# A change to a kernel

A Trainium2 kernel in Tile. Each change is traced through the code before it is run; then its result is given, and at the end why.

## The inputs

From the reference program:

~~~python
D_MODEL = 1024
BATCH = 1
SEQ = 512
DEPTH = 2
DEC_BATCH = 1
DEC_SEQ = 512
PAST_LEN = 128
HEAD_DIM = 64
ATTN_PATTERNS = ((128, 1), (512, 4), (2048, 16))
N_PATTERNS = len(ATTN_PATTERNS)
ATTN_HEADS_PER_GROUP = 4
N_ATTN_HEADS = N_PATTERNS * ATTN_HEADS_PER_GROUP
ATTN_WIDTH = N_ATTN_HEADS * HEAD_DIM
ATTN_OUT = ATTN_HEADS_PER_GROUP * HEAD_DIM
ALIBI_MAX_EXP = 8.0
HYENA_WIDTH = D_MODEL // 4
HYENA_BANDS = 16
HYENA_EMB = 2 * HYENA_BANDS + 1
HYENA_FFN = 64
HYENA_TARGET = 1e-2
HYENA_FAST_DECAY = 0.3
HYENA_SLOW_DECAY = 1.5
IN_PROJ_WIDTH = 3 * ATTN_WIDTH + 3 * HYENA_WIDTH
MIX_OUT_WIDTH = ATTN_OUT + HYENA_WIDTH
RWKV_HEAD = 64
RWKV_HEADS = D_MODEL // RWKV_HEAD
DECAY_LORA = max(32, int(round(1.8 * D_MODEL ** 0.5 / 32)) * 32)
AAA_LORA = max(32, int(round(1.8 * D_MODEL ** 0.5 / 32)) * 32)
GATE_LORA = max(32, int(round(0.6 * D_MODEL ** 0.8 / 32)) * 32)
D_FF = ((8 * D_MODEL) // 3 + 127) // 128 * 128
RMS_EPS = 1e-6
GN_EPS = 64e-5
~~~

The reference program's inputs, by name, type and shape:

~~~text
x_prompt: float32 [1, 512, 1024]
x_sample: float32 [1, 512, 1024]
c_prompt: float32 [1, 1024]
c_sample: float32 [1, 1024]
l0_ada_w: float32 [1024, 6144]
l0_ada_b: float32 [6144]
l0_norm1: float32 [1024]
l0_norm2: float32 [1024]
l0_w_in: float32 [1024, 3072]
l0_short_w: float32 [3, 768]
l0_short_b: float32 [768]
l0_filt_w1: float32 [33, 64]
l0_filt_b1: float32 [64]
l0_filt_w2: float32 [64, 64]
l0_filt_b2: float32 [64]
l0_filt_w3: float32 [64, 64]
l0_filt_b3: float32 [64]
l0_filt_w4: float32 [64, 512]
l0_filt_freq: float32 [64]
l0_filt_bias: float32 [256]
l0_w_out: float32 [512, 1024]
l0_ffn_up: float32 [1024, 5632]
l0_ffn_conv_w: float32 [3, 2816]
l0_ffn_conv_b: float32 [2816]
l0_ffn_down: float32 [2816, 1024]
l1_ada_w: float32 [1024, 6144]
l1_ada_b: float32 [6144]
l1_norm1: float32 [1024]
l1_norm2: float32 [1024]
l1_mu: float32 [6, 1024]
l1_w_r: float32 [1024, 1024]
l1_w_k: float32 [1024, 1024]
l1_w_v: float32 [1024, 1024]
l1_w_o: float32 [1024, 1024]
l1_w0: float32 [2, 1024]
l1_w1: float32 [2, 1024, 64]
l1_w2: float32 [2, 64, 1024]
l1_a0: float32 [2, 1024]
l1_a1: float32 [2, 1024, 64]
l1_a2: float32 [2, 64, 1024]
l1_g1: float32 [1024, 160]
l1_g2: float32 [160, 1024]
l1_k_k: float32 [1024]
l1_k_a: float32 [1024]
l1_r_k: float32 [16, 64]
l1_ln_w: float32 [1024]
l1_ln_b: float32 [1024]
l1_ffn_up: float32 [1024, 5632]
l1_ffn_conv_w: float32 [3, 2816]
l1_ffn_conv_b: float32 [2816]
l1_ffn_down: float32 [2816, 1024]
final_norm: float32 [1024]
~~~

## The kernel

This version passes the check below. Parts that the changes do not touch are left out, as marked.

~~~python
import itertools
import math
from contextlib import ExitStack
import concourse.bass as bass
import concourse.tile as tile
from concourse import mybir
F32 = mybir.dt.float32
F32R = mybir.dt.float32r
AF = mybir.ActivationFunctionType
ALU = mybir.AluOpType
AX = mybir.AxisListType
PSUM = bass.MemoryType.PSUM
DRAM = bass.MemoryType.DRAM
D = 1024
L = 512
NS = 2
T = NS * L
KC = D // 128
DFF = 2816
NF = DFF // 128
NIN = 24
LORA = 64
GL = 160
C = 32
GRAIN, BEHIND = 1, True
SPLIT, WAVE = 2, 8
PW = [25, 40, 463, 20, 380, 20, 1800, 95, 50, 25, 10, 240, 21, 10, 435]
NCH = L // C
NPAIR = NCH // 2
VEC = {}
def _vec_layout():
    at = 0
    for name, n in (("adab0", 48), ("adab1", 48), ("n1_0", 8), ("n2_0", 8), ("n1_1", 8), ("n2_1", 8), ("fin", 8),
                    ("sw", 18), ("sb", 6), ("fbias", 2), ("cw0", 66), ("cb0", 22), ("cw1", 66), ("cb1", 22),
                    ("mu", 48), ("w0", 16), ("a0", 16), ("kk", 8), ("ka", 8), ("rk", 8), ("lnw", 8), ("lnb", 8),
                    ("fb1", 1), ("fb2", 1), ("fb3", 1), ("freq", 1), ("fw", 8), ("rest", 1)):
        VEC[name] = at
        at += n
    return at
NV = _vec_layout()
class K:
    def __init__(self, tc, a, outs):
        self.tc, self.nc, self.a, self.o = tc, tc.nc, a, outs
        self.ctx = ExitStack()
        self.side = ["left", "right"]
        self.grain, self.behind, self.last = KC, False, None
    def pool(self, name, bufs=1, space=None, ctx=None, side=None):
        kw = {} if space is None else {"space": space}
        if side:
            kw["side"] = side
        return (ctx or self.ctx).enter_context(self.tc.tile_pool(name=name, bufs=bufs, **kw))
    def ps(self, name="ps"):
        pool = self.psm[self.cur] or self.psl or self.psd
        return pool.tile([128, 512], F32, tag="pd" if pool is self.psd else "ps", name=name)
    def v(self, name, i=0, n=1):
        return self.vecs[:, VEC[name] + i:VEC[name] + i + n]
    def after(self, ins, prev):
        self.tc.add_manual_dep(ins.ins, prev.ins.name, mybir.DependencyInfo(mybir.DependencyClass.NoSync,
                               mybir.DependencyReason.DATA), reason="psum group order")
    def mm(self, *a, **k):
        return self.nc.tensor.matmul(*a, **k)
    def tr(self, *a, **k):
        return self.nc.tensor.transpose(*a, **k)
    @staticmethod
    def weave(*gens):
        live = [[0.0, g] for g in gens]
        while live:
            e = min(live, key=lambda e: e[0])
            r = next(e[1], None)
            if r is None:
                live.remove(e)
            else:
                e[0] += r + 1e-3
                yield r
    def load_w(self, src, nk, m=128, rows=128):
        nc = self.nc
        pool = self.wq.get(self.cur, self.wp)
        n = nk * m
        raw = self.wp.tile([128, 1024], F32, tag="wraw", bufs=2, name="wraw")[:rows, :n]
        nc.scalar.dma_start(raw, src)
        hi, lo = [], []
        for o in range(0, n, 512):
            w = min(512, n - o)
            h = pool.tile([128, 512], F32R, tag="whi", bufs=3, name="whi")[:rows, :w]
            nc.scalar.copy(h, raw[:, o:o + w])
            for p in range(0, w, 512):
                w2 = min(512, w - p)
                l = pool.tile([128, 512], F32R, tag="wlo", bufs=3, name="wlo")[:rows, :w2]
                nc.gpsimd.tensor_tensor(l, raw[:, o + p:o + p + w2], h[:, p:p + w2].bitcast(F32), ALU.subtract)
                lo += [l[:, i:i + m] for i in range(0, w2, m)]
            hi += [h[:, i:i + m] for i in range(0, w, m)]
        return hi, lo
    def mm3(self, out, w, x, first, last):
        nc = self.nc
        self.mm(out, w[0], x[0], start=first, stop=False)
        self.mm(out, w[0], x[1], start=False, stop=False)
        self.last = self.mm(out, w[1], x[0], start=False, stop=last)
    def dense(self, src, nk, xs, evac, m=128, before=()):
        wh, wl = self.load_w(src, nk, m)
        ps = self.psd.tile([128, 512], F32, tag="pd", name="pd")
        for k in range(nk):
            self.mm3(ps[:m], (wh[k], wl[k]), xs(k), k == 0, k == nk - 1)
            if (k + 1) % self.grain == 0 and k + 1 < nk:
                yield self.grain * 648
        yield from before
        evac(ps[:m])
        yield (nk % self.grain or self.grain) * 648
    def split(self, pool, src, shape, tag, bufs, hi_act=True, lo_eng=None):
        nc = self.nc
        hi = pool.tile(shape, F32R, tag=tag + "h", bufs=bufs, name=tag + "h")
        lo = pool.tile(shape, F32R, tag=tag + "l", bufs=bufs, name=tag + "l")
        if hi_act:
            nc.scalar.copy(hi, src)
        else:
            nc.vector.tensor_copy(hi, src)
        (lo_eng or nc.vector).tensor_tensor(lo, src, hi.bitcast(F32), ALU.subtract)
        return hi, lo
    def setup(self):
# ... lines 119 to 121 left out
        self.psd = self.pool("psd", bufs=3, space=PSUM)
        self.dp = self.pool("dram", space=DRAM)
        cp = self.cp
        self.cT = cp.tile([128, KC, NS], F32, name="cT")
        nc.scalar.dma_start(self.cT, a["cT"])
        self.vecs = cp.tile([128, NV], F32, name="vecs")
        nc.scalar.dma_start(self.vecs, a["vecs"])
        self.ident = cp.tile([128, 128], F32, name="ident")
        nc.scalar.dma_start(self.ident, a["ident"])
        self.ones = cp.tile([128, 128], F32, name="ones")
        nc.vector.memset(self.ones, 1.0)
        self.mhalf = cp.tile([128, 8], F32, name="mhalf")
        nc.vector.memset(self.mhalf, -0.5)
        self.rc = [cp.tile([128, 4], F32, name=f"rc{s}") for s in range(NS)]
        self.c0 = ExitStack()
        self.sc = self.pool("sc", ctx=self.c0, side="right").tile([128, KC, 32], F32, name="sc")
        nc.vector.memset(self.sc, 0.0)
        self.stp = self.pool("st", ctx=self.c0, side="right")
        self.c1 = ExitStack()
        self.hf = self.pool("hf", ctx=self.c1, side="right")
        self.small = []
        for n, shape in (("feat", [33, 512]), ("filt_w1", [33, 64]), ("filt_w2", [64, 64]), ("filt_w3", [64, 64])):
            t = self.hf.tile(shape, F32, name=n)
            nc.scalar.dma_start(t, a[n])
            self.small.append(t)
        sg = cp.tile([128, KC, NS], F32, name="sg")
        nc.scalar.activation(sg, self.cT, AF.Sigmoid)
        nc.vector.tensor_tensor(self.sc[:, :, 0:NS], sg, self.cT, ALU.mult)
        self.ada = [cp.tile([128, 48, NS], F32, name=f"ada{l}") for l in range(2)]
        self.A, self.psm, self.psl, self.at, self.wq = {}, {}, None, {}, {}
        self.r = [cp.tile([128, L], F32, name=f"r{s}") for s in range(NS)]
        sd = lambda n, shape: self.dp.tile(shape, F32, name=n)
# ... lines 154 to 157 left out
    def xsrc(self, i, s):
        return self.a["xT"][:, :, s * L:s * L + L] if i == 0 else self.xd[i, s]
    def ada_params(self, l, order, side):
        nc = self.nc
        for g in order:
            with ExitStack() as ctx:
                ap = self.pool(f"ada{l}{g}", bufs=1, ctx=ctx, side=side)
                ps = self.ps()
                for k in range(KC):
                    w = ap.tile([128, 4, 512], F32, tag="adaw", bufs=3, name="adaw")
# ... lines 168 to 172 left out
                m = ap.tile([128, 512], F32, tag="adam", name="adam")
# ... lines 174 to 183 left out
    def mod_cols(self, l, which):
        nc = self.nc
        o = 24 * which
        if (l, which) not in self.A:
            A = self.cp.tile([128, KC, NS], F32, name=f"A{l}{which}")
            nv = self.v(f"n{which + 1}_{l}", 0, 8)
            for s in range(NS):
                nc.vector.scalar_tensor_tensor(A[:, :, s], self.ada[l][:, o + 8:o + 16, s], 1.0, nv, ALU.add, ALU.mult)
            self.A[l, which] = A
        return self.A[l, which], self.ada[l][:, o:o + 8]
    def load_x(self, pool, i, s):
        x = [pool.tile([128, L], F32, name=f"x{c}") for c in range(KC)]
        for c in range(KC):
            self.nc.sync.dma_start(x[c], self.xsrc(i, s)[:, c])
        return x
    def stat_add(self, s, c, x, sq):
        nc = self.nc
        if c == 0:
            nc.scalar.activation(self.r[s], x, AF.Square)
        else:
            t = sq()
            nc.scalar.activation(t, x, AF.Square)
            nc.vector.tensor_tensor(self.r[s], self.r[s], t, ALU.add)
    def stat_end(self, s):
        nc = self.nc
        yield 3000
        ps = self.psd.tile([128, 512], F32, tag="pd", name="pd")
# ... lines 211 to 218 left out
        ps = self.psd.tile([128, 512], F32, tag="pd", name="pd")
        self.mm(ps, self.ones, self.r[s], start=True, stop=True)
        nc.scalar.copy(self.r[s], ps)
        yield 4000
    def modnorm(self, l, which, s, x, tmp, pool=None, keep=None):
        nc = self.nc
        A, B = self.mod_cols(l, which)
        hs = {}
        for c in range(KC):
            t = tmp.tile([128, L], F32, tag="nt", bufs=2, name="nt")
            nc.vector.tensor_tensor(t, x[c], self.r[s], ALU.mult)
            h = t if keep is None else keep(c)
            nc.scalar.activation(h, t, AF.Identity, bias=B[:, c, s:s + 1], scale=A[:, c, s:s + 1])
            if keep is None:
                hs[c] = self.split(pool, t, [128, L], f"h{c}", 1, lo_eng=nc.gpsimd if c % 2 else None)
        return hs
    def residual(self, pool, src, dst, l, row, s, m, ps):
        nc = self.nc
        t = pool.tile([128, L], F32, tag="res", bufs=2, name="res")
        nc.sync.dma_start(t, src[:, m])
        nc.vector.scalar_tensor_tensor(t, ps, self.ada[l][:, row + m, s:s + 1], t, ALU.mult, ALU.add)
        nc.sync.dma_start(dst[:, m], t)
        self.stat_add(s, m, t, lambda: pool.tile([128, L], F32, tag="sq", name="sq"))
    def dwconv(self, t, ps, w, b):
        nc = self.nc
        nc.scalar.activation(t, ps, AF.Identity, bias=b, scale=w(1))
        nc.vector.scalar_tensor_tensor(t[:, 1:], ps[:, :L - 1], w(0), t[:, 1:], ALU.mult, ALU.add)
        nc.vector.scalar_tensor_tensor(t[:, :L - 1], ps[:, 1:], w(2), t[:, :L - 1], ALU.mult, ALU.add)
    def ffn(self, l, s, groups=(4, 4, 4, 4, 3, 3)):
        nc, a, side = self.nc, self.a, self.side[s]
        G0 = max(groups)
        with ExitStack() as ctx:
# ... lines 251 to 262 left out
            for G in groups:
                mids = []
                for j in range(j0, j0 + G):
                    act = tp.tile([128, L], F32, tag="fa", bufs=2, name="fa")
                    def evac_a(ps, j=j, act=act):
                        self.dwconv(act, ps, lambda i: self.v(f"cw{l}", i * NF + j), self.v(f"cb{l}", j))
                        nc.scalar.activation(act, act, AF.Gelu_apprx_tanh)
                    def evac_g(ps, j=j, act=act):
                        nc.vector.tensor_tensor(act, act, ps, ALU.mult)
                        mids.append(self.split(mp, act, [128, L], "mid", G0))
                    yield from self.dense(a[f"up{l}"][j], KC, xs, evac_a)
                    yield from self.dense(a[f"up{l}"][NF + j], KC, xs, evac_g)
                for m in range(KC):
                    def evac_d(ps, m=m):
                        nc.vector.scalar_tensor_tensor(x[m], ps, self.ada[l][:, 40 + m, s:s + 1], x[m], ALU.mult, ALU.add)
                        if j0 + G == NF:
                            if l == 0:
                                nc.sync.dma_start(self.xd[2, s][:, m], x[m])
                            self.stat_add(s, m, x[m], lambda: tp.tile([128, L], F32, tag="fa", bufs=2, name="sq"))
# ... lines 282 to 289 left out
    def perm(self, ap, g, b):
        if g == 0:
            return ap[:, b * 128:b * 128 + 128]
        return ap.rearrange("p (i r) -> p r i", r=4)[:, b]
    def unperm(self, ap, g):
        return ap if g == 0 else ap.rearrange("p (i r) -> p r i", r=4)
    def unperm_src(self, ap, g):
        return ap if g == 0 else ap.rearrange("p (r i) -> p r i", r=4)
    def hyena_filter(self):
        nc, a, tp = self.nc, self.a, self.hf
        dc = tp.tile([128, 4, 512], F32, name="dc")
        df = tp.tile([128, 4, 512], F32, name="df")
        w4 = tp.tile([64, 512], F32, name="w4")
        win = tp.tile([128, 4, 256], F32, name="win")
# ... lines 304 to 306 left out
        fb = tp.tile([64, 3], F32, name="fb")
# ... lines 308 to 312 left out
        c1 = 6.28125
        c2 = float(math.floor((two_pi - c1) * 2 ** 21) / 2 ** 21)
        c3 = two_pi - c1 - c2
        MAGIC = 12582912.0
        for i, w in enumerate((w1, w2, w3)):
            ps = self.ps()
            self.mm(ps[:64], w, h, start=True, stop=True)
            z = tp.tile([64, 512], F32, tag="fz", name="fz")
            nc.scalar.activation(z, ps[:64], AF.Identity, bias=fb[:, i:i + 1], scale=fq)
            n = tp.tile([64, 512], F32, tag="fn", name="fn")
# ... lines 323 to 327 left out
            h = tp.tile([64, 512], F32, tag="fh", name="fh")
# ... lines 329 to 331 left out
        P = tp.tile([128, 4, 256], F32, name="P")
        Q = tp.tile([128, 4, 256], F32, name="Q")
        hw = tp.tile([128, 4, 2, 256], F32, name="hw")
# ... lines 335 to 344 left out
        one = tp.tile([128, 128], F32, name="one")
        nc.vector.memset(one, 1.0)
        ps = self.ps()
# ... lines 348 to 350 left out
        rn = tp.tile([128, 256], F32, name="rn")
# ... lines 352 to 355 left out
        alt = tp.tile([128, 4, 128], F32, name="alt")
# ... lines 357 to 359 left out
        F = tp.tile([128, 10, 256], F32, name="F")
# ... lines 361 to 377 left out
        yield 0
        self.c1.close()
    def attention(self, s, hs, ap, op, then, early):
        nc, a = self.nc, self.a
        xs = lambda k: hs[k]
        nd = op.tile([128, 3, 4, 2, 4], F32, name="nd")
        z = op.tile([128, 516], F32, name="places")
        nc.sync.dma_start(z, a["places"])
        nm, den = nd[:, :, :, 0], nd[:, :, :, 1]
        rel = ap.tile([128, 640], F32, name="rel")
        nc.sync.dma_start(rel, a["rel"])
        O, V, qk = {}, {}, {}
        def project(g, hp):
            if hp == 0:
                V[g] = ap.tile([128, 4, 256], F32, tag="V", bufs=2, name="V")
                pv = [self.psd.tile([128, 512], F32, tag="pd", name="pv") for _ in range(2)]
                for i in range(2):
                    wh, wl = self.load_w(a["wva"][g, :, i * 4:i * 4 + 4], 4, 256)
                    for k0 in (0, 2):
                        for b in range(4):
                            o = pv[b // 2][:, b % 2 * 256:b % 2 * 256 + 256]
                            for k in (k0, k0 + 1):
                                first, last = i + k + b % 2 == 0, i + k == 4
                                hh, hl = (self.perm(t, g, b) for t in hs[i * 4 + k])
                                self.mm(o, hh, wh[k], start=first, stop=False, skip_group_check=True)
                                self.mm(o, hl, wh[k], start=False, stop=False, skip_group_check=True)
                                self.mm(o, hh, wl[k], start=False, stop=last, skip_group_check=True)
                    yield 48 * 109
                for b in range(0, 4, 2):
                    nc.scalar.copy(V[g][:, b:b + 2], pv[b // 2].rearrange("p (b c) -> p b c", b=2))
            qk[g, hp] = []
            for i, m in enumerate((g * 2 + hp, 6 + g * 2 + hp)):
                t = ap.tile([128, L], F32, tag=f"qk{i}", bufs=2, name=f"qk{i}")
                qk[g, hp].append(t)
                yield from self.dense(a["win"][m], KC, xs, lambda ps: nc.scalar.activation(t, ps, AF.Copy, scale=0.125 if i == 0 else 1.0))
        parts = [(g, hp) for g in range(3) for hp in range(2)]
        yield from project(*parts[0])
# ... lines 415 to 420 left out
    def attend(self, ap, g, hp, qk, V, rel, nm, den, O, op):
# ... lines 422 to 424 left out
        for h in range(2):
# ... lines 426 to 430 left out
            if g == 0:
                for b in range(4):
# ... lines 433 to 436 left out
                    sb = ap.tile([128, 512], F32, tag="sb", bufs=3, name="sb")
# ... lines 438 to 443 left out
            else:
# ... lines 445 to 447 left out
                sb = ap.tile([128, 512], F32, tag="sb", bufs=3, name="sb")
# ... lines 449 to 455 left out
        t = op.tile([128, L], F32, tag=f"O{g}{hp}", name="O")
        nc.scalar.copy(self.unperm(t, g), self.unperm_src(ops, g))
        O[g, hp] = t
    def attend_blocks(self, ap, g, head, row, blocks, V, nm, den, ops, last):
        nc = self.nc
        for b, p, keys in blocks:
# ... lines 462 to 466 left out
            pt = ap.tile([128, 384], F32, tag="pt", bufs=2, name="pt")
# ... lines 468 to 478 left out
    def combine(self, s, ap, nd, z, O, out):
        nc = self.nc
        ps = self.ps()
# ... lines 482 to 488 left out
        t = [ap.tile([128, 4, 4], F32, name=f"cmb{i}") for i in range(2)]
        e, de = [ap.tile([128, 3, 4, 4], F32, name=f"cme{i}") for i in range(2)]
# ... lines 491 to 514 left out
    def hyena_in(self, s, hs, pool, tmp):
        nc = self.nc
        xs = lambda k: hs[k]
        x0 = [pool.tile([128, L], F32, name=f"hx{i}") for i in range(2)]
        z = [pool.tile([128, L], F32, name=f"hz{i}") for i in range(2)]
        for part, c in ((1, 0), (1, 1), (2, 0), (2, 1), (0, 0), (0, 1)):
            i = part * 2 + c
            def evac(ps):
                if part == 2:
                    t = tmp.tile([128, L], F32, tag="sb", bufs=3, name="hv")
                else:
                    t = (x0 if part == 0 else z)[c]
                self.dwconv(t, ps, lambda j: self.v("sw", j * 6 + i), self.v("sb", i))
                if part == 2:
                    nc.gpsimd.tensor_tensor(z[c], z[c], t, ALU.mult)
            yield from self.dense(self.a["win"][18 + i], KC, xs, evac)
        self.hy = x0, z
    def hyena_tables(self, tp):
        nc, a = self.nc, self.a
        dc = tp.tile([128, 4, 512], F32, name="dc")
        df = tp.tile([128, 4, 512], F32, name="df")
        di = tp.tile([128, 4, 512], F32, name="di")
        F = tp.tile([128, 10, 256], F32, name="F")
        for t, n in ((dc, a["dftc"]), (df, a["dftf"]), (F, self.specd), (di, a["dfti"])):
            nc.sync.dma_start(t, n)
        return dc, df, di, F
    def hyena_conv(self, s, x0, z, mixed, mixp, side, tables):
        nc, a = self.nc, self.a
        with ExitStack() as ctx:
# ... lines 544 to 546 left out
            zt = tp.tile([128, 4, 256], F32, name="zt")
# ... lines 548 to 553 left out
            YR = tp.tile([128, 4, 256], F32, name="YR")
            YS = tp.tile([128, 4, 256], F32, name="YS")
            for f in range(4):
# ... lines 557 to 561 left out
                FR, FS = F[:, f], F[:, 4 + f]
                FR0, FS0 = (F[:, 8], F[:, 9]) if f == 0 else (FR, FS)
                t1 = tp.tile([128, 2, 256], F32, tag="hy1", name="hy1")
# ... lines 565 to 571 left out
            for c in range(2):
# ... lines 573 to 578 left out
                t = tp.tile([128, L], F32, tag="hyo", name="hyo")
# ... lines 580 to 583 left out
    def stats0(self, s):
        tp = self.stp
        for c in range(KC):
            x = tp.tile([128, L], F32, tag="x", bufs=2, name="x")
            self.nc.sync.dma_start(x, self.xsrc(0, s)[:, c])
            self.stat_add(s, c, x, lambda: tp.tile([128, L], F32, tag="sq", bufs=2, name="sq"))
            yield 500
        yield from self.stat_end(s)
    def mixer0(self, s):
        nc, a, side = self.nc, self.a, self.side[s]
        with ExitStack() as ctx:
            c3 = ctx.enter_context(ExitStack())
            self.psm[s] = self.pool(f"psm0{s}", bufs=5, space=PSUM, ctx=c3, side=side)
            zp = self.pool(f"hz{s}", ctx=ctx, side=side)
            att = [zp.tile([128, L], F32, name=f"att{i}") for i in range(2)]
            tables, c4 = [], ctx.enter_context(ExitStack())
            with ExitStack() as c1:
                hp = self.pool(f"h{s}", ctx=c1, side=side)
                with ExitStack() as c2:
                    x = self.load_x(self.pool(f"x0{s}", ctx=c2, side=side), 0, s)
                    tmp = self.pool(f"nrm{s}", ctx=c2, side=side)
                    if s == 0:
                        for c in range(KC):
                            self.stat_add(s, c, x[c], lambda: tmp.tile([128, L], F32, tag="sq", bufs=2, name="sq"))
# ... lines 608 to 612 left out
                yield "ready"
                ap = self.pool(f"att{s}", ctx=c1, side=side)
                yield from self.attention(s, hs, ap, zp, self.hyena_in(s, hs, zp, ap), lambda: s == 0 and tables.append(self.hyena_tables(self.pool("hct", ctx=c4, side=self.side[1]))))
            yield "conv"
            x0, z = self.hy
            mixp = self.pool(f"mixed{s}", ctx=ctx, side=side)
            mixed = {}
            with ExitStack() as c1:
                cp = self.pool(f"cm{s}", ctx=c1, side=side)
                yield from self.weave(self.hyena_conv(s, x0, z, mixed, mixp, side, tables), self.combine(s, cp, *self.at_out, att))
                for c in range(2):
                    mixed[c] = self.split(mixp, att[c], [128, L], f"mx{c}", 1)
            c3.close()
            c4.close()
            yield "out0"
# ... lines 628 to 631 left out
    def mixer1(self, s):
        nc, a, side = self.nc, self.a, self.side[s]
        with ExitStack() as ctx:
            with ExitStack() as c1:
                yield from self.rw_project(s, c1)
            yield "loop"
            with ExitStack() as c1:
                yield from self.rw_loop(s, c1)
            self.psl = None
            yield "out1"
            mp = self.pool(f"rwo{s}", ctx=ctx, side=side)
            tp = self.pool(f"rwt{s}", ctx=ctx, side=side)
            m = {}
            for c in range(KC):
                t = tp.tile([128, L], F32, tag="yl", bufs=2, name="yl")
# ... lines 647 to 652 left out
    def rw_project(self, s, ctx):
        nc, a, side = self.nc, self.a, self.side[s]
        sc = lambda key, c: self.rwd[key, s][c]
        mp = self.pool(f"xm{s}", ctx=ctx, side=side)
        hsel = mp.tile([128, 2, 32], F32, name="hsel")
        nc.sync.dma_start(hsel, a["hsel"])
        ka2 = mp.tile([128, KC], F32, name="ka2")
        nc.vector.tensor_scalar(ka2, self.v("ka", 0, KC), -2.0, 2.0, ALU.mult, ALU.add)
        rn = mp.tile([128, L], F32R, name="rn")
        o2 = self.pool(f"hid{s}", ctx=ctx, side=side)
        if s == 0:
            self.wq[0] = self.pool("wq", ctx=ctx, side=side)
            ctx.callback(lambda: self.wq.pop(0))
        c1 = ctx.enter_context(ExitStack())
        hp = self.pool(f"h1{s}", ctx=c1, side=side)
        o1 = self.pool(f"po{s}", ctx=c1, side=side)
        mu1 = hp.tile([128, 6 * KC], F32, name="mu1")
        nc.vector.tensor_scalar(mu1, self.v("mu", 0, 6 * KC), -1.0, 1.0, ALU.mult, ALU.add)
        mu2 = hp.tile([128, 6 * KC], F32, name="mu2")
        nc.vector.tensor_scalar(mu2, self.v("mu", 0, 6 * KC), 0.5, None, ALU.mult)
        h = [hp.tile([128, L + 2], F32, name=f"hp{c}") for c in range(KC)]
        A, B = self.mod_cols(1, 0)
        for c in range(KC):
# ... lines 676 to 679 left out
            nc.vector.tensor_tensor(t, t, self.r[s], ALU.mult)
            nc.scalar.activation(t, t, AF.Identity, bias=B[:, c, s:s + 1], scale=A[:, c, s:s + 1])
        yield "project"
        xx, xs = [], {}
        def neighbours(c, pool, tag, bufs):
            n = pool.tile([128, L], F32, tag=tag, bufs=bufs, name="xmn")
            nc.gpsimd.tensor_tensor(n, h[c][:, 0:L], h[c][:, 2:L + 2], ALU.add)
            return n
        def differences(pool):
            for c in range(KC):
                n = neighbours(c, pool, f"xx{c}", 1)
                nc.vector.scalar_tensor_tensor(n, n, 0.5, h[c][:, 1:L + 1], ALU.mult, ALU.subtract)
                xx.append(n)
                yield 1200
        def mix(i):
            for c in range(KC):
                j = i * KC + c
                t = o1.tile([128, L], F32, tag="xmf", bufs=2, name="xmf")
                if xx:
                    nc.vector.scalar_tensor_tensor(t, xx[c], self.v("mu", j), h[c][:, 1:L + 1], ALU.mult, ALU.add)
                else:
                    n = neighbours(c, o1, "t1", 2)
                    nc.scalar.activation(t, h[c][:, 1:L + 1], AF.Copy, scale=mu1[:, j:j + 1])
                    nc.vector.scalar_tensor_tensor(t, n, mu2[:, j:j + 1], t, ALU.mult, ALU.add)
                xs[c] = self.split(mp, t, [128, L], "xm", 8, lo_eng=nc.gpsimd if xx and c % 2 else None)
                yield 900
        def new(tag, bufs=2, pool=None):
            return (pool or o1).tile([128, L], F32, tag=tag, bufs=bufs, name=tag)
        def put(key, c, t):
            nc.sync.dma_start(sc(key, c), t)
        def get(key, c, tag, **kw):
            t = new(tag, **kw)
            nc.sync.dma_start(t, sc(key, c))
            return t
        if s == 0:
            yield from differences(self.pool(f"xx{s}", ctx=c1, side=side))
        pn = self.psd.tile([128, 512], F32, tag="pd", name="pn")
        yield from mix(2)
        yield "mixed"
        late = []
        def k_evac(ps, c):
            while late:
                late.pop()()
            t = new("t1")
            nc.scalar.copy(t, ps)
            put("k", c, t)
            sq = new("t1")
            nc.scalar.activation(sq, ps, AF.Square, scale=self.v("kk", c))
            q = slice(c // 2 * 32, c // 2 * 32 + 32)
            late.append(lambda: self.mm(pn[q], hsel[:, c % 2], sq, start=c % 2 == 0, stop=c % 2 == 1))
        def r_evac(ps, c):
            t = new("t1")
            nc.scalar.copy(t, ps)
            put("r", c, t)
        def wide(name, evac, before):
            now = dict(xs)
            for c in range(KC):
                yield from self.dense(a[name][c], KC, lambda k: now[k], lambda ps: evac(ps, c), before=before if c == KC - 1 else ())
        yield from wide("wk", k_evac, mix(0))
        late.pop()()
        t = new("t1")
        nc.scalar.activation(t, pn, AF.Sqrt)
        nc.vector.tensor_scalar(t, t, 1e-12, None, ALU.max)
        nc.vector.reciprocal(t, t)
        hi = o1.tile([128, L], F32R, tag="t1", bufs=2, name="rnh")
        nc.scalar.copy(hi, t)
        nc.vector.scalar_tensor_tensor(rn, hi.bitcast(F32), self.v("rest"), t, ALU.mult, ALU.add)
        yield from wide("wr", r_evac, mix(4))
        yield "half"
        hid = {}
        for n, key, nxt in (("a", "la1", 1), ("w", "lw1", 5), ("g", "lg1a", None), ("g", "lg1b", 3)):
            m = 32 if key == "lg1b" else 128
            def evac(ps):
                t = new("t1")[:m]
                nc.scalar.activation(t, ps, {"a": AF.Copy, "w": AF.Tanh, "g": AF.Sigmoid}[n])
                if key == "lg1a":
                    hid[key] = self.split(o2, t, [m, L], key, 1)
                    return
                for d in range(1 if n == "g" else 2):
                    st = o2.tile([128, L], F32R, name=f"{key}{d}")
# ... lines 760 to 772 left out
        blk = o1.tile([128, 128], F32, name="blkp")
        nc.sync.dma_start(blk, a["blk"])
        hselt = o1.tile([128, 2, 128], F32R, name="hselt")
# ... lines 776 to 778 left out
        self.psm[s] = None if s else self.pool(f"psp{s}", bufs=5, space=PSUM, ctx=ctx, side=side)
        def bonus(c, t, k):
            p2 = self.ps()
            self.mm(p2, blk, k, start=True, stop=True)
            nc.vector.tensor_tensor(k, t, p2, ALU.mult)
            put("bon", c, k)
        for c in range(KC):
# ... lines 786 to 811 left out
            nc.gpsimd.tensor_tensor(ks, al[0], al[1], ALU.add)
            nc.scalar.activation(ks, ks, AF.Identity, bias=ka2[:, c:c + 1], scale=self.v("ka", c))
            nc.vector.tensor_tensor(ks, ks, k, ALU.mult)
            nc.vector.scalar_tensor_tensor(k, r, self.v("rk", c), ks, ALU.mult, ALU.mult)
            yield 8 * 216
            ps = self.ps()
            self.mm3(ps, (wh[4], wl[4]), hid["lg1a"], True, False)
            nc.gpsimd.tensor_copy(wh[5][64:96], wl[5][64:96].bitcast(F32))
            self.last = self.mm(ps, wh[5][0:96], hid["lg1b", 0][0:96], start=False, stop=True)
            gt = new("po")
            nc.scalar.copy(gt, ps)
            put("g", c, gt)
            yield 4 * 216
            late.append((c, t, k))
            p2 = self.ps()
            for i in range(4):
                self.tr(p2[:, i * 128:i * 128 + 128], t[:, i * 128:i * 128 + 128], self.ident)
            p3 = p2.rearrange("p (g v) -> p g v", v=64)
            mean = o1.tile([128, 8], F32, tag="vm", bufs=2, name="vm")
# ... lines 831 to 836 left out
            yield 440
        bonus(*late.pop())
    def rw_loop(self, s, ctx):
        nc, a = self.nc, self.a
        P = lambda n, b=1: self.pool(f"{n}{s}", bufs=b, ctx=ctx, side=self.side[s])
        self.psl = self.psm[s] = self.pool(f"psl{s}", bufs=3, space=PSUM, ctx=ctx, side=self.side[s])
        px = self.pool(f"pxu{s}", bufs=1, space=PSUM, ctx=ctx, side=self.side[s])
        rc = P("rwc")
        self.rmask = rc.tile([128, 2, 2, 64], F32, name="rmask")
        nc.sync.dma_start(self.rmask, a["rmask"])
        self.smask = rc.tile([128, L], mybir.dt.bfloat16, name="smask")
        nc.vector.memset(self.smask, 1.0)
        nc.vector.memset(self.smask.rearrange("p (n t) -> p n t", t=C)[:, :, 0:1], 0.0)
        self.ka1 = rc.tile([128, KC], F32, name="ka1")
        nc.vector.tensor_scalar(self.ka1, self.v("ka", 0, KC), -1.0, 1.0, ALU.mult, ALU.add)
        self.pin, self.tmp, self.per = P("pin"), P("tmp"), P("per", 2)
        NW = KC + NCH // WAVE - 1
        self.X = px.tile([128, 2, 512], F32, name="X")
        nc.vector.memset(self.X, 0.0)
        self.G = rc.tile([128, NW * WAVE, 2, 2], F32, name="G")
        nc.gpsimd.memset(self.G, 0.0)
        self.Sg = self.per.tile([128, 2, 2, 64], F32, tag="Sg", bufs=1, name="Sg")
        nc.gpsimd.memset(self.Sg, 0.0)
        self.S = None
        pairs = [[dict(c=c, d=d, a=c % 2, r=1 - c % 2) for d in range(2)] for c in range(KC)]
        for p in pairs:
            for st in p:
                st["own"] = p[0]
        def prepare(c):
            if c >= KC:
                return [iter(())] * 3
            f = [self.rw_front(s, st) for st in pairs[c]]
            return f + [self.rw_back(s, pairs[c])]
        def step(g, n=1):
            for _ in range(n):
                next(g, 0)
        now = prepare(0)
        for g in now:
            for _ in g:
                yield 2000
        plan = {0: (0, 0), 1: (0,), 2: (0,), 3: (0, 1), 4: (0, 1), 5: (0, 1), 6: (0, 1), 7: (0, 1), 8: (0, 1), 9: (1, 3), 10: (1,), 11: (1, 3), 12: (1, 3), 13: (1,),
                **{n: (2,) for n in range(14, 23)}}
        now = prepare(1)
        step(now[0])
        post = iter(())
        for w in range(NW):
            live = [st for c in range(max(0, w - NCH // WAVE + 1), min(KC, w + 1)) for st in pairs[c]]
            for n, r in enumerate(self.rw_steps(w, live)):
                for g in plan.get(n, ()):
                    step((now + [post])[g])
                yield r
            for g in now + [post]:
                sum(g)
            now = prepare(w + 2)
            step(now[0])
            c = w - NCH // WAVE + 1
            post = self.rw_post(c, s, pairs[c][0]) if c >= 0 else iter(())
        sum(post)
        yield 0
    def rw_front(self, s, st):
# ... lines 897 to 899 left out
        tmp, pin, per = self.tmp, self.pin, self.per
        ch = lambda ap: ap.rearrange("p (n t) -> p n t", t=C)
        eo = lambda ap: ap.rearrange("p n (k e) -> p n k e", e=SPLIT)
        def spread(ap):
            v = ap.rearrange("p n (e k) -> p n k e", e=SPLIT)
            return v if d else v[:, :, ::-1, ::-1]
        tile1 = lambda tag, i, shape, bufs: per.tile(shape, F32, tag=f"{tag}{i}", bufs=bufs[i], name=tag)
        def load(key, tag):
            t = pin.tile([128, L], F32, tag=tag, name="ld_" + tag)
            nc.sync.dma_start(t, self.rwd[key, s][c])
            return t
# ... lines 911 to 917 left out
        E = tmp.tile([128, NCH, C + 1], F32, tag="E", name="E")
# ... lines 919 to 921 left out
        em = tmp.tile([128, L], F32, tag="em", name="em")
        nc.scalar.activation(em, cs, AF.Exp, scale=kap)
        yield 0
        nc.gpsimd.tensor_copy(self.gate_of(st, 0, NCH), E[:, ::-1, 0] if d else E[:, :, C])
        BK = tmp.tile([128, NCH, 2, C], F32, tag="big", bufs=2, name="BK")
# ... lines 927 to 931 left out
        AR = st["AR"] = [None] * 4
# ... lines 933 to 946 left out
        if d == 0:
            st["s1"] = self.dp.tile([64, C, C], F32, tag="inv1", bufs=2, name="inv1")
        s1 = own["s1"]
        ps = [self.ps() for _ in range(2)]
# ... lines 951 to 967 left out
        if d:
            U = own["U"] = tmp.tile([128, C, C], F32, tag="big", bufs=2, name="U")
            W = own["W"] = tmp.tile([128, C, C // SPLIT], F32, tag="W", name="W")
# ... lines 971 to 974 left out
        TBK = st["TBK"] = [None] * 4
# ... lines 976 to 985 left out
    def gate_of(self, st, m0, m1):
        t0 = WAVE * st["c"]
        return self.G[:, t0 + m0:t0 + m1, st["d"], st["c"] % 2]
    @staticmethod
    def place(ap, q, i):
        return ap[q * 64 + i * 32:q * 64 + i * 32 + 32]
    def rw_back(self, s, pair):
        nc = self.nc
        per, tmp = self.per, self.tmp
        c, ia, ir, U, W = (pair[0][n] for n in ("c", "a", "r", "U", "W"))
        s2 = self.dp.tile([64, C, C], F32, tag="inv2", bufs=2, name="inv2")
        K = C // SPLIT
        U4, W4 = (x.rearrange("p (e k) c -> p e k c", e=SPLIT) for x in (U, W))
        for j in range(C - 1):
            k, e = j // SPLIT, j % SPLIT
            shape = [128, SPLIT, K - k, k + 1]
            w = tmp.tile([128, 144], F32, tag="sub", name="sub")[:, :SPLIT * (K - k) * (k + 1)].rearrange("p (e k c) -> p e k c", e=SPLIT, k=K - k)
# ... lines 1003 to 1022 left out
        pair[0]["Y"] = per.tile([128, 4, 128], F32, tag="Y", bufs=3, name="Y")
        UV = pair[0]["UV"] = [per.tile([128, 2, 128], F32, tag=f"UV{i}", bufs=(3, 2, 2, 3)[i], name="UV") for i in range(4)]
# ... lines 1025 to 1028 left out
    def rw_steps(self, w, live):
        nc, per, X = self.nc, self.per, self.X
        H = [slice(h * 64, h * 64 + 64) for h in range(2)]
        UV = lambda st, j: st["own"]["UV"][j // 2][:, j % 2]
        gate = []
        begun = set()
        def mm(out, bank, rows, wt, x, stop):
            i = self.mm(out, wt, x, start=(bank, rows[0]) not in begun, stop=stop, skip_group_check=True)
            begun.update((bank, r) for r in rows)
            if self.behind and gate and self.last is not None:
                self.after(i, self.last)
            gate.clear()
        for i in range(WAVE):
            tau = w * WAVE + i
            begun.clear()
            gate.append(1)
            us = []
            for st in live:
                m = tau - WAVE * st["c"]
                d = st["d"]
                n = NCH - 1 - m if d else m
                us.append((st, m, d, st["c"] % 2, n, n // 2, n % 2))
            V0 = tau % 2 * 128
            sv = lambda g: slice(V0 + g * 64, V0 + g * 64 + 64)
            uu = lambda g: slice(256 + g * 64, 320 + g * 64)
            ss = lambda g: slice(384 + g * 64, 448 + g * 64)
            for st, m, d, g, n, j, q in us:
                for h in range(2):
                    if m:
                        mm(X[H[q], h, sv(g)], h, (2 * q, 2 * q + 1), st["AR"][m // 4][H[h], n % 4].rearrange("p b t -> p (b t)"), self.S[H[h], d, g], False)
            for h in range(2):
                for st, m, d, g, n, j, q in us:
                    vr = slice(q * 64 + st["r"] * 32, q * 64 + st["r"] * 32 + 32)
                    mm(self.place(X, q, st["a"])[:, h, sv(g)], h, (2 * q + st["a"],), st["Am"][m // 8][vr, h, j % 4, st["a"] * C:st["a"] * C + C], UV(st, j)[vr, H[h]], True)
            xs = per.tile([128, 2, 2, 64], F32, tag="xs", bufs=1, name="xs")
            nc.scalar.activation(xs, X[:, :, V0:V0 + 128].rearrange("p h (g v) -> p h g v", g=2), AF.Copy, scale=-1.0)
            yield PW[6] * (1 if w < KC else PW[8] / 100)
            gate.append(1)
            for h in range(2):
                for st, m, d, g, n, j, q in us:
                    ur = slice(q * 64 + st["a"] * 32, q * 64 + st["a"] * 32 + 32)
                    mm(X[ur, h, uu(g)], h, (2 * q + st["a"],), st["Am"][m // 8][ur, h, j % 4, st["a"] * C:st["a"] * C + C], xs[ur, h, g], True)
            for st, m, d, g, n, j, q in us:
                ur = slice(q * 64 + st["a"] * 32, q * 64 + st["a"] * 32 + 32)
                dst = UV(st, j)[ur].rearrange("p (h v) -> p h v", h=2)
                nc.scalar.copy(dst, X[ur, :, uu(g)])
            yield PW[6] * (1 if w < KC else PW[8] / 100)
            gate.append(1)
            for h in range(2):
                for st, m, d, g, n, j, q in us:
                    mm(self.place(X, q, st["r"])[:, h, sv(g)], h, (2 * q + st["r"],), st["Am"][m // 8][H[q], h, j % 4, st["r"] * C:st["r"] * C + C], UV(st, j)[H[q], H[h]], True)
            for st, m, d, g, n, j, q in us:
                for h in range(2):
                    if m < NCH - 1:
                        mm(X[H[h], d, ss(g)], d, (2 * h, 2 * h + 1), st["TBK"][m // 4][H[q], n % 4 // 2, H[h]], UV(st, j)[H[q], H[h]], True)
            S = self.S = per.tile([128, 2, 2, 64], F32, tag="S", bufs=1, name="S")
            nc.vector.tensor_tensor(S, X[:, :, 384:512].rearrange("p d (g v) -> p d g v", g=2), self.Sg, ALU.add)
            Sg = self.Sg = per.tile([128, 2, 2, 64], F32, tag="Sg", bufs=1, name="Sg")
            nc.gpsimd.tensor_tensor(Sg, S, self.G[:, tau, :, :, None].to_broadcast([128, 2, 2, 64]), ALU.mult)
            if i == WAVE - 1:
                nc.gpsimd.memset(Sg[:, :, (w + 1) % 2], 0.0)
            for st, m, d, g, n, j, q in us:
                dst = st["own"]["Y"][(n % 4) * 32:(n % 4) * 32 + 32, n // 4].rearrange("p (h v) -> p h v", h=2)
                src = self.place(X, q, st["r"])[:, :, sv(g)]
                if m >= NCH // 2:
                    nc.vector.tensor_tensor(dst, dst, src, ALU.add)
                else:
                    nc.scalar.copy(dst, src)
            yield PW[6] * (1 if w < KC else PW[8] / 100)
    def rw_post(self, c, s, st):
        nc, tmp = self.nc, self.tmp
        Y = st["Y"]
        def load(key):
            t = tmp.tile([128, L], F32, tag="g", name=key)
            nc.sync.dma_start(t, self.rwd[key, s][c])
            return t
        bon = load("bon")
        y8 = Y.rearrange("p i (h v) -> p (i h) v", h=2)
        sq = tmp.tile([128, 8, 64], F32, tag="em", name="psq")
        nc.scalar.activation(sq, y8, AF.Square)
        var = tmp.tile([128, 8], F32, tag="pvar", name="pvar")
        nc.vector.tensor_reduce(var, sq, AX.X, ALU.add)
        nc.vector.tensor_scalar(var, var, 1.0 / 64, 64e-5, ALU.mult, ALU.add)
        nc.gpsimd.tensor_tensor(var, var, self.mhalf, ALU.pow)
        nc.vector.tensor_tensor(sq, y8, var[:, :, None].to_broadcast([128, 8, 64]), ALU.mult)
        yield 0
        ps = self.ps()
# ... lines 1116 to 1118 left out
        nc.scalar.activation(y, ps, AF.Identity, bias=self.v("lnb", c), scale=self.v("lnw", c))
# ... lines 1120 to 1125 left out
    def thread(self, s):
        yield from self.mixer0(s)
        yield "ffn0"
        yield from self.ffn(0, s)
        yield "mixer1"
        yield from self.mixer1(s)
        yield "ffn1"
        yield from self.ffn(1, s)
        yield "end"
    def extra(self, *gens):
        for g in gens:
            yield from g
        yield "end"
    def run(self, *steps):
        live = [[g, stop, float(w), 0.0, *share] for g, stop, w, *share in steps if self.at.get(g[0]) != stop or stop is None]
# ... lines 1141 to 1181 left out
def _blocks(np, w, m):
    k, n = w.shape
    return np.ascontiguousarray(w.reshape(k // 128, 128, n // m, m).transpose(2, 1, 0, 3))
# ... lines 1185 to 1192 left out
    def put(name, arr, rows=128):
        arr = np.asarray(arr).reshape(-1, rows)
        vec[:rows, VEC[name]:VEC[name] + arr.shape[0]] = arr.T
# ... lines 1196 to 1242 left out
def constants(np):
    o = {}
    f = np.float32
    FAR = f(1e32)
# ... lines 1247 to 1302 left out
def build(tc, a, o):
    k = K(tc, a, o)
    k.program()
def kernel(**inputs):
# ... lines 1307 to 1311 left out
    a = {n: nc.dram_tensor("in_" + n, v.shape, mybir.dt.from_np(v.dtype), kind="ExternalInput").ap() for n, v in arrays.items()}
    o = {"yT": nc.dram_tensor("out_yT", (128, KC, T), F32, kind="ExternalOutput").ap()}
# ... lines 1314 to 1319 left out
~~~

## The check

Each version is built for the chip and then run in the instruction-level simulator with its race detector on. The run must end, and the outputs must be finite and agree with the reference within bounds. A version can fail by a data race, a semaphore race, a deadlock, NaN or inf, wrong values, a read of memory that it has not written, or a refusal by the build. The simulator fills memory that was never written with NaN and refuses most reads of bytes that still belong to an earlier tile. Tile gives a tile its slot at its first write; tiles of one tag take their slots in the order in which the code first writes them, while other ready work may be reordered; a deadlock over slots is found when the kernel is built. The race detector takes semaphore waits and drains, with what follows from them, as order. Queue order serves between TensorE's matmuls and transposes, except in the row-tile case below; on another engine it does not order a compute instruction's write after an earlier compute instruction's read, whatever the distance. It also counts as data races, when nothing orders them, two engines on one PSUM bank and 32-partition quadrant, reads included; two matmuls from different row tiles of one tiling mode into one bank and quadrant; and two Pool instructions in which different Q7 cores both read or both write the same 16 partitions, the cores being counted from each operand's start partition. A wait on an engine's compute instruction covers its earlier compute instructions. Most reads of SBUF or PSUM bytes last written under another tensor's name are refused, padding included.

## Change 1, to the kernel above

~~~diff
--- before.py
+++ after.py
@@ -119,7 +119,7 @@
         nc, a = self.nc, self.a
         self.cp = self.pool("const")
         self.wp = self.pool("w")
-        self.psd = self.pool("psd", bufs=3, space=PSUM)
+        self.psd = self.pool("psd", bufs=2, space=PSUM)
         self.dp = self.pool("dram", space=DRAM)
         cp = self.cp
         self.cT = cp.tile([128, KC, NS], F32, name="cT")
@@ -593,7 +593,7 @@
         nc, a, side = self.nc, self.a, self.side[s]
         with ExitStack() as ctx:
             c3 = ctx.enter_context(ExitStack())
-            self.psm[s] = self.pool(f"psm0{s}", bufs=5, space=PSUM, ctx=c3, side=side)
+            self.psm[s] = self.pool(f"psm0{s}", bufs=6, space=PSUM, ctx=c3, side=side)
             zp = self.pool(f"hz{s}", ctx=ctx, side=side)
             att = [zp.tile([128, L], F32, name=f"att{i}") for i in range(2)]
             tables, c4 = [], ctx.enter_context(ExitStack())
@@ -839,7 +839,7 @@
     def rw_loop(self, s, ctx):
         nc, a = self.nc, self.a
         P = lambda n, b=1: self.pool(f"{n}{s}", bufs=b, ctx=ctx, side=self.side[s])
-        self.psl = self.psm[s] = self.pool(f"psl{s}", bufs=3, space=PSUM, ctx=ctx, side=self.side[s])
+        self.psl = self.psm[s] = self.pool(f"psl{s}", bufs=2, space=PSUM, ctx=ctx, side=self.side[s])
         px = self.pool(f"pxu{s}", bufs=1, space=PSUM, ctx=ctx, side=self.side[s])
         rc = P("rwc")
         self.rmask = rc.tile([128, 2, 2, 64], F32, name="rmask")
@@ -851,8 +851,9 @@
         nc.vector.tensor_scalar(self.ka1, self.v("ka", 0, KC), -1.0, 1.0, ALU.mult, ALU.add)
         self.pin, self.tmp, self.per = P("pin"), P("tmp"), P("per", 2)
         NW = KC + NCH // WAVE - 1
-        self.X = px.tile([128, 2, 512], F32, name="X")
-        nc.vector.memset(self.X, 0.0)
+        self.X = [px.tile([128, 2, 512], F32, name=f"X{i}") for i in range(2)]
+        for x in self.X:
+            nc.vector.memset(x, 0.0)
         self.G = rc.tile([128, NW * WAVE, 2, 2], F32, name="G")
         nc.gpsimd.memset(self.G, 0.0)
         self.Sg = self.per.tile([128, 2, 2, 64], F32, tag="Sg", bufs=1, name="Sg")
@@ -1027,7 +1028,7 @@
                 nc.sync.dma_start(self.place(UV[i], u % 2, ir)[:, u // 2], self.rwd["v", s][c, u * 32:u * 32 + 32, i * 128:i * 128 + 128])
         yield 0
     def rw_steps(self, w, live):
-        nc, per, X = self.nc, self.per, self.X
+        nc, per = self.nc, self.per
         H = [slice(h * 64, h * 64 + 64) for h in range(2)]
         UV = lambda st, j: st["own"]["UV"][j // 2][:, j % 2]
         gate = []
@@ -1048,10 +1049,8 @@
                 d = st["d"]
                 n = NCH - 1 - m if d else m
                 us.append((st, m, d, st["c"] % 2, n, n // 2, n % 2))
-            V0 = tau % 2 * 128
-            sv = lambda g: slice(V0 + g * 64, V0 + g * 64 + 64)
-            uu = lambda g: slice(256 + g * 64, 320 + g * 64)
-            ss = lambda g: slice(384 + g * 64, 448 + g * 64)
+            X = self.X[tau % 2]
+            sv, uu, ss = (lambda g, o=o: slice(o + g * 64, o + g * 64 + 64) for o in (0, 128, 256))
             for st, m, d, g, n, j, q in us:
                 for h in range(2):
                     if m:
@@ -1061,7 +1060,7 @@
                     vr = slice(q * 64 + st["r"] * 32, q * 64 + st["r"] * 32 + 32)
                     mm(self.place(X, q, st["a"])[:, h, sv(g)], h, (2 * q + st["a"],), st["Am"][m // 8][vr, h, j % 4, st["a"] * C:st["a"] * C + C], UV(st, j)[vr, H[h]], True)
             xs = per.tile([128, 2, 2, 64], F32, tag="xs", bufs=1, name="xs")
-            nc.scalar.activation(xs, X[:, :, V0:V0 + 128].rearrange("p h (g v) -> p h g v", g=2), AF.Copy, scale=-1.0)
+            nc.scalar.activation(xs, X[:, :, 0:128].rearrange("p h (g v) -> p h g v", g=2), AF.Copy, scale=-1.0)
             yield PW[6] * (1 if w < KC else PW[8] / 100)
             gate.append(1)
             for h in range(2):
@@ -1082,7 +1081,7 @@
                     if m < NCH - 1:
                         mm(X[H[h], d, ss(g)], d, (2 * h, 2 * h + 1), st["TBK"][m // 4][H[q], n % 4 // 2, H[h]], UV(st, j)[H[q], H[h]], True)
             S = self.S = per.tile([128, 2, 2, 64], F32, tag="S", bufs=1, name="S")
-            nc.vector.tensor_tensor(S, X[:, :, 384:512].rearrange("p d (g v) -> p d g v", g=2), self.Sg, ALU.add)
+            nc.vector.tensor_tensor(S, X[:, :, 256:384].rearrange("p d (g v) -> p d g v", g=2), self.Sg, ALU.add)
             Sg = self.Sg = per.tile([128, 2, 2, 64], F32, tag="Sg", bufs=1, name="Sg")
             nc.gpsimd.tensor_tensor(Sg, S, self.G[:, tau, :, :, None].to_broadcast([128, 2, 2, 64]), ALU.mult)
             if i == WAVE - 1:
~~~

### Trace

1. The diff, hunk by hunk.
- `psd` (PSUM, tag `pd`) goes from 3 slots to 2.
- `psm0{s}` goes from 5 to 6.
- `psl{s}` goes from 3 to 2.
- `self.X` becomes two tiles, `X0` and `X1`, each `[128, 2, 512]` and each memset.
- `rw_steps` drops the shared `X` and takes `X = self.X[tau % 2]`. `sv`, `uu` and `ss` now start at columns 0, 128 and 256.
- The reads for `xs` and `S` move to 0:128 and 256:384.

2. Bank totals. One X tile holds 2*512*4 = 4096 bytes per partition, which is two 2 KiB banks, so the pair takes 4.
- Mixer0: 2 + 6 = 8.
- Projection with `psp{s}`: 2 + 5 = 7.
- Loop: 2 + 2 + 4 = 8.

The old totals were 3+5, 3+5 and 3+3+2, all 8, so no further PSUM pool was live beside these. Space is sufficient. The names `X0` and `X1` give separate tiles, in the manner of `name=f"r{s}"`.

3. The generator of lambdas. `(lambda g, o=o: slice(...) for o in (0, 128, 256))` yields three functions, and each binds its own `o` as a default. For g=0,1 this gives sv 0:64 and 64:128, uu 128:192 and 192:256, ss 256:320 and 320:384. They are disjoint and all fall inside one bank per h (or per d, for `ss`).

4. Do the accumulation flags survive the alternation?
- `begun.clear()` runs at each step. The first matmul on a bank and quadrant has start=True, which clears the bits of that bank × quadrant; later ones find clear bits at new columns and overwrite, or add in `sv`.
- At tau=0 the tile is X0, with m=0: there is no S term and the `Am` product starts each quadrant it touches.
- At tau=1 the tile is X1 with m=1: the S term covers quadrants 2q and 2q+1, then `Am` adds.
- At tau=2 X0 returns and each group is started again.

The keys `(bank, row)` concern only the current X, and `begun` never crosses a step. The logic holds.

5. Stale columns. At w=0 only c=0 lives, so the g=1 columns are read by `xs` and `S` without a matmul. Both tiles were memset over 0:512, so the data is finite zero. At m=15 the `ss` matmul is skipped, and `S` reads the value of step tau-2 instead of tau-1. Does that reach an output? Pair c ends at tau=8c+15, in w=c+1. There `nc.gpsimd.memset(Sg[:, :, (w + 1) % 2], 0.0)` zeroes parity c%2, and the next pair skips the S term under `if m:`. The stale S is dropped. At w=8 the group without a pair has G zeroed and its S is never consumed.

6. Overlap of `Y` reads with the next step. The ScalarE or VectorE copy from X0 now meets TensorE writes to X1, in other banks. X0 is rewritten two steps later, and Tile tracks that same-tensor dependency with semaphores. No conflict comes from here.

7. `psl` with 2 slots. `rw_front` takes `ps = [self.ps() for _ in range(2)]`, which fits exactly two. The uses between are left out, and thread 1's `rw_project` also falls back on `psl` through `self.psm[s] = None if s else ...`. A cycle would need one holder to depend on a later claimant. The printed projection lines load `wh, wl` for their own use and take a tile; the front pair needs no such weights in the lines shown. This place stays unproved, with less slack than before.

8. `psd` with 2 slots, projection part. `pn` is first written by `late.pop()()` in the evac of c=1 and is held through the whole of `wk`. One slot remains for own dense tiles and the other thread's. Each dense loads its weights before its first write, and thread 0 uses the separate pool `wq`, so a claimant that waits does not withhold weights from the holder there. Slow but no printed cycle, as long as the other thread runs only `dense`.

9. `psd` in `attention.project`. `pv = [self.psd.tile(...) for _ in range(2)]` now takes both slots. Both are written in the i=0 pass (b=0,1 into pv[0], b=2,3 into pv[1]), and neither is released until the copies after i=1. Between them stands `yield 48 * 109`. Can another generator's `dense` enter there, and does it matter?
- Weights of i=0: `load_w(..., 4, 256)` has n=1024, so 2 `whi` and 2 `wlo` of 3 slots each, from the shared `wp`.
- Another `dense` enters: n = 8*128 = 1024, so 2 `whi` and 2 `wlo` again, gained as the i=0 matmuls finish. Then its `pd` tile is the third of that tag and needs a slot of pv[0] or pv[1]. Its matmuls wait, and its 2 `whi` stay held.
- i=1 resumes: it needs 2 `whi`, for `wh[0..1]` and `wh[2..3]`. Only one of 3 slots is free. The second waits for the other dense's matmuls.
- Those wait for pv's release, which waits for the i=1 matmuls with k=2,3, last=True at k=3. This is a closed circle.

Reordering of ready work does not help: slots of `whi` go in code order, and the other dense wrote its two earlier. With 3 `pd` slots the third was free and the circle did not exist.

10. Does such an interleaving occur? `run` and `program` are left out. The printed parts point to two threads advanced by turns: `thread(s)` yields phase names, `side` splits the memory in left and right, `run` takes steps with weights, and `self.wq` separates weights by `self.cur`. `ffn` uses only `psd`, so it can stand beside the other thread's `psm0{s}` under the full bank budget. Thread 0 in `ffn0` beside thread 1 in attention fits this exactly. The yield of about 5232 occurs once for each g between the passes, and one dense costs 8*648 = 5184, so a dense in the gap is likely. Within one thread, `attend` takes tiles from `psm` and makes no such circle.

11. Weighing. The new X layout closes: `begun.clear()`, the two memsets and the Sg memset cover it. The chief fault is the `pd`/`whi` circle of step 9, found when the kernel is built, before any value is computed. It depends on the unseen scheduler of the two threads, but the printed structure favours it. A circle in `psl` would give the same kind of failure. The forecast is a slot deadlock at build, with a pass possible if attention's projection is never interleaved with another dense.

Verdict before the run: it deadlocks (chance of passing: 24 in 100).

### Result

The version deadlocked.

~~~text
DeadlockException: Deadlock detected!
Tile wraw_3785 (needed by I-3786, InstDMACopy from kernel.py::80) is waiting for a slot of tag 'wraw' (without tag= or offset=, a tile's tag is its name) of pool 'w' (bufs=2); all of that tag's slots are held by wraw_3648, wraw_3733.
Tile pd_3619 (needed by I-3620, InstMatmult from kernel.py::61) is waiting for a slot of tag 'pd' (without tag= or offset=, a tile's tag is its name) of pool 'psd' (bufs=2); all of that tag's slots are held by pv_3548, pv_3549.
Tile whi_3654 (needed by I-3655, InstTensorCopy from kernel.py::85) is waiting for a slot of tag 'whi' (without tag= or offset=, a tile's tag is its name) of pool 'w' (bufs=3); all of that tag's slots are held by whi_3611, whi_3615, whi_3650.
If the tiles on a line above must be live at the same time, raise bufs= for their tag or give some of them another tag.
  line 1313, in kernel: with tile.TileContext(nc) as tc:
~~~

## Trying a fix

Step 9 found it: `pv_3548` and `pv_3549` fill `psd`, so `pd_3619` waits. Its likely weights `whi_3611` and `whi_3615`, with `whi_3650`, block `whi_3654` of pass i=1; `wraw_3785` only queues behind. The repair moves `pv` to the thread's `psm`, leaving `pd` for dense tiles.

~~~diff
--- before.py
+++ after.py
@@ -391,5 +391,5 @@
             if hp == 0:
                 V[g] = ap.tile([128, 4, 256], F32, tag="V", bufs=2, name="V")
-                pv = [self.psd.tile([128, 512], F32, tag="pd", name="pv") for _ in range(2)]
+                pv = [self.ps("pv") for _ in range(2)]
                 for i in range(2):
                     wh, wl = self.load_w(a["wva"][g, :, i * 4:i * 4 + 4], 4, 256)
~~~

An intruding `dense` now finds a `pd` slot, finishes and frees its `whi`, so pass i=1 completes. Bank totals stay at 8. `pv` takes two of six `psm0{s}` slots, leaving four where attention had five; its omitted lines likely need about three. The larger doubt is `psl` with 2 slots, shared by the loop and the other thread's projection, where a second deadlock may have been hidden. A pass is somewhat likelier than not. Chance of passing: 62 in 100.

The patched version passed the check.

The run confirms the circle and that moving `pv` cures it; nothing was run on a chip. It also answers the forecast's doubts: two `psl` slots and four remaining `psm0{s}` slots, a guess at left-out lines, sufficed. Attention gives up one slot; the X tiles stay doubled. "leaving `pd` for dense tiles" is too wide: `stat_end` and `pn` use that tag, and `pn` still holds a slot through `wk`. "Bank totals stay at 8" holds for mixer0, where `pv` now lives, and for the loop; step 2 counts 7 for the projection.

## Why change 1 failed

The rule comes from the message and the check: slots of a tag go in code order, and a tile waits while all are held. Tiles held across a `yield` must therefore not need a further slot that another generator can take first and keep while it waits for those tiles.

The same lines stood in the passing kernel, where a third `pd` slot let the `dense` finish.

On a chip. The build stops while the instructions are being ordered, so no program exists and nothing reaches a chip.

The trace in hindsight. The forecast was right, and step 9 decided it. Two steps have a flaw in a detail. Step 7 says that the printed projection lines load `wh, wl`; beside the `self.ps()` tile they only use them, and the load stands in left-out lines. Step 8 says thread 0 "uses the separate pool `wq`", but `raw = self.wp.tile(...)` stays shared, so that separation is only partial.

Step 10 rested on the left-out `run` and `program`; the message settles that a dense did enter the gap. It does not say whose. Step 7's doubt about two `psl` slots is settled by the patched version, which keeps them and passed. Step 8's `pn` keeps its `pd` slot there too, so with two slots that hold alone makes no deadlock.

To carry over. When a PSUM tag shared by interleaved generators loses a slot, find tiles of that tag that can fill it and are held across a `yield` while their holder still needs another slot, such as one for weights. Then count whether another generator can take that slot first and keep it while it waits for those tiles.
